# A change to a kernel

A Trainium2 kernel in raw Bass. Each change is traced through the code before it is run; then its result is given, and at the end why.

## The inputs

From the reference program:

~~~python
D_MODEL = 2048
BATCH = 1
SEQ = 256
DEPTH = 1
DEC_BATCH = 8
DEC_SEQ = 8
PAST_LEN = 2048
PAGE_SIZE = 128
RWKV_WIDTH = D_MODEL // 2
HEAD_DIM = 64
N_HEADS = RWKV_WIDTH // HEAD_DIM
POOL_WIDTH = D_MODEL // 2
POOL_WINDOWS = (2, 4, 8, 16)
N_POOL_GROUPS = len(POOL_WINDOWS)
POOL_GROUP = POOL_WIDTH // N_POOL_GROUPS
POOL_BUF = max(POOL_WINDOWS) - 1
PLE_DIM = 256
DECAY_RANK = max(32, int(round(1.8 * D_MODEL ** 0.5 / 32)) * 32)
AAA_RANK = max(32, int(round(1.8 * D_MODEL ** 0.5 / 32)) * 32)
MV_RANK = max(32, int(round(1.3 * D_MODEL ** 0.5 / 32)) * 32)
N_BRANCH = 2
IN_COLS = 4 * RWKV_WIDTH + 2 * POOL_WIDTH + N_BRANCH * D_MODEL
RMS_EPS = 1e-6
GN_EPS = 64e-5
DECAY_SCALE = 0.606531
kernel_name = "rwkv7_pool_gated_hybrid_step"
_drawn_inputs = setup_inputs
def setup_inputs(seed: int = 0) -> dict:
    key = jax.random.key(seed)
    ks = iter(jax.random.split(key, 48))
    nrm = lambda shape, s: jax.random.normal(next(ks), shape, jnp.float32) * s
    uni = lambda shape: jax.random.uniform(next(ks), shape, jnp.float32)
    L, R, P, D = DEPTH, RWKV_WIDTH, POOL_WIDTH, D_MODEL
    return {
        "x_prompt": nrm((BATCH, SEQ, D), 1.0),
        "x_sample": nrm((DEC_BATCH, DEC_SEQ, D), 1.0),
        "state_wkv": nrm((L, DEC_BATCH, N_HEADS, HEAD_DIM, HEAD_DIM), 0.3),
        "state_shift": nrm((L, DEC_BATCH, D), 1.0),
        "state_pool": nrm((L, DEC_BATCH, POOL_BUF, P), 1.0),
        "p_prompt": nrm((L, BATCH, SEQ, PLE_DIM), 1.0),
        "p_sample": nrm((L, DEC_BATCH, DEC_SEQ, PLE_DIM), 1.0),
        "norm_pre": 1.0 + nrm((L, D), 0.05),
        "norm_post": 1.0 + nrm((L, D), 0.05),
        "w_in": nrm((L, D, IN_COLS), D ** -0.5),
        "mu_rkv": uni((L, 3, R)),
        "mu_lora": uni((L, 3, D)),
        "w0": nrm((L, R), 1.0),
        "w1": nrm((L, D, DECAY_RANK), D ** -0.5),
        "w2": nrm((L, DECAY_RANK, R), 0.5 * DECAY_RANK ** -0.5),
        "a0": nrm((L, R), 0.1),
        "a1": nrm((L, D, AAA_RANK), D ** -0.5),
        "a2": nrm((L, AAA_RANK, R), 0.5 * AAA_RANK ** -0.5),
        "v0": nrm((L - 1, R), 0.1),
        "v1": nrm((L - 1, D, MV_RANK), D ** -0.5),
        "v2": nrm((L - 1, MV_RANK, R), 0.5 * MV_RANK ** -0.5),
        "k_k": 0.85 + nrm((L, R), 0.05),
        "k_a": 1.0 + nrm((L, R), 0.05),
        "r_k": nrm((L, R), 0.1),
        "ln_w": 1.0 + nrm((L, R), 0.05),
        "ln_b": nrm((L, R), 0.01),
        "pool_w": nrm((L, N_POOL_GROUPS, POOL_GROUP, POOL_GROUP), POOL_GROUP ** -0.5),
        "pool_scale": 1.0 + nrm((L, P), 0.05),
        "w_branch": nrm((L, N_BRANCH, R, D), R ** -0.5),
        "w_out": nrm((L, D, D), D ** -0.5),
        "w_ple": nrm((L, PLE_DIM, D), PLE_DIM ** -0.5),
        "w_ple_gate": nrm((L, D, D), D ** -0.5),
    }
def setup_inputs(seed=0):
    import zlib
    import numpy as np
    out = dict(_drawn_inputs(seed))
    spreads = {}
    factors = {'k_k': 19.081, 'ln_b': 21.841, 'pool_scale': 2.856, 'ln_w': 4.417}
    for name, (base, spread) in spreads.items():
        noise = np.random.default_rng([zlib.crc32(name.encode()), seed]).standard_normal(out[name].shape)
        drawn = base * np.exp(spread * noise) if base else spread * noise
        out[name] = __import__('jax').numpy.asarray(drawn.astype(out[name].dtype))
    for name, factor in factors.items():
        out[name] = (out[name] * factor).astype(out[name].dtype)
    return out
~~~

## The kernel

This version passes the check below. Parts that the changes do not touch are left out, as marked.

~~~python
from contextlib import ExitStack
import numpy as np
import concourse.bass as bass
from concourse import mybir
F32 = mybir.dt.float32
F32R = mybir.dt.float32r
BF16 = mybir.dt.bfloat16
ALU = mybir.AluOpType
ACT = mybir.ActivationFunctionType
ds = bass.ds
P = 128
D = 2048
# ... lines 13 to 15 left out
HD = 64
# ... lines 17 to 19 left out
T = TP + NB * TB
# ... lines 21 to 23 left out
G = T // C
# ... lines 25 to 59 left out
MU_R, MU_K, MU_V, W0, A0, K_K, K_A, R_K, LN_W, LN_B, OM_R, OM_K, OM_V, OM_KA = range(14)
NPAR, NROW = 14, 10
# ... lines 62 to 64 left out
CF = {}
CM = {}
def _columns(table, *widths):
    at = 0
    for name, width in widths:
# ... lines 70 to 76 stand in the diff
def shape_constants():
    f = np.zeros((P, N_CF), np.float32)
    p = np.arange(P)
    head, row = p // HD, p % HD
    def put(table, arr, name, value):
        a, b = table[name]
        arr[:, a:b] = value.reshape(P, b - a)
    put(CF, f, "ident", np.eye(P))
    put(CF, f, "istk", (row[:, None] == np.arange(HD)[None]))
    same = head[:, None] == head[None]
# ... lines 87 to 92 stand in the diff
    put(CF, f, "batch", (row // TB)[:, None] == np.arange(NB)[None])
    put(CF, f, "eps", np.broadcast_to(np.array([RMS_EPS, GN_EPS]), (P, 2)))
    put(CF, f, "count", np.broadcast_to(np.array([[1.0 / min(t + 1, w) for t in range(16)] for w in WINDOWS]), (P, 4, 16)))
    put(CF, f, "upper", (row % OCT < 4) * 1.0)
    put(CF, f, "lowers", (row % OCT >= 4) * 1.0)
    put(CF, f, "unit", (row % 4)[:, None] == np.arange(4)[None])
    put(CF, f, "octs", (row // OCT)[:, None] == np.arange(C // OCT)[None])
    m = np.zeros((P, N_CM), np.float32)
    s, t = row[:, None, None], np.arange(C)[None, None, :]
    g = np.arange(G)[None, :, None]
    seq = (g < GP) | (s // TB == t // TB)
    put(CM, m, "incl", (s <= t) & seq)
    def level(b):
        inside = (s // (2 * b) == t // (2 * b)) & ((s // b) % 2 == 0) & ((t // b) % 2 == 1)
        return np.broadcast_to(inside, (P, GP, C))
    put(CM, m, "inner", (s // OCT == t // OCT) & (s < t) & seq)
# ... lines 109 to 111 left out
    def diagonal(x):
        x = np.broadcast_to(x, (P, G, C))[:, :, None, :] & (head[:, None, None, None] == np.arange(2)[None, None, :, None])
        return x
    put(CM, m, "strict", diagonal((s < t) & seq))
    put(CM, m, "lower", diagonal((s > t) & seq))
    return f, m
def build(nc, x_prompt, x_sample, state_wkv, state_shift, state_pool, p_prompt, p_sample, norm_pre, norm_post,
# ... lines 119 to 121 left out
    with ExitStack() as ctx:
        base = (nc.sbuf_base + 31) // 32 * 32
        used = {}
        def at(word, name, shape, dt=F32):
            size = int(np.prod(shape[1:])) * (2 if dt == BF16 else 4)
            used[name] = (word, word + (size + 3) // 4)
            return nc.alloc_sbuf_tensor_at(name, list(shape), dt, offset=base + 4 * word)
        class Region:
            def __init__(self, start):
                self.next = start
            def take(self, name, shape, dt=F32):
                t = at(self.next, name, shape, dt)
                self.next = (used[name][1] + 7) // 8 * 8
                return t
# ... lines 136 to 141 stand in the diff
        hl = fixed.take("hl", [P, KT * TS], F32R)
        wraw = fixed.take("wraw", [P, SLOTS, KC * P])
        wh = fixed.take("wh", [P, SLOTS, KC * P], F32R)
        wl = fixed.take("wl", [P, SLOTS, KC * P], F32R)
        ya_start = fixed.next
        yf = fixed.take("yf", [P, PAIRS * T])
        gp = fixed.take("gp", [P, 8, T])
        t1 = fixed.take("t1", [RANK, T])
        la = fixed.take("la", [RANK, T])
        arena = fixed.next
        r1 = Region(arena)
        zsh = r1.take("zsh", [P, T])
        kS = r1.take("kS", [P, T])
        rS = r1.take("rS", [P, T])
        vS = r1.take("vS", [P, T])
        gS = r1.take("gS", [P, T])
        cur_p = r1.take("cur_p", [P, NPAR])
        cur_m = r1.take("cur_m", [P, NPAR])
# ... lines 160 to 164 left out
        dh = at(used["xt"][0], "dh", [P, KT * T])
        ht = r0.take("ht", [P, 2, D])
        xw = at(used["ht"][0], "xw", [P, 4, T])
# ... lines 168 to 172 left out
        lw1 = at(ya_start, "lw1", [P, KT, RANK])
        la1 = at(used["lw1"][1], "la1", [P, KT, RANK])
        junk = at(used["la1"][1], "junk", [P, D])
        assert used["junk"][1] <= used["gp"][1]
# ... lines 177 to 192 left out
        sq = r1.take("sq", [P, T])
# ... lines 194 to 196 left out
        cl = r1.take("cl", [P, T])
        rn = r1.take("rn", [P, T])
        pd = r1.take("pd", [P, T])
        pi = r1.take("pi", [P, T])
        kf = r1.take("kf", [P, T])
        bv = r1.take("bv", [P, T])
        kkn = r1.take("kkn", [P, T])
# ... lines 204 to 207 left out
        ARB = r1.take("ARB", [P, G, C])
        ARK = r1.take("ARK", [P, G, C])
# ... lines 210 to 216 left out
        tails = r1.take("tails", [P, 2, C])
        xpB = at(used["sq"][0], "xpB", [P, NB, C])
        xpK = r1.take("xpK", [P, NB, C])
        so = r1.take("so", [P, NB, C])
# ... lines 221 to 227 stand in the diff
        rows2 = scratch.take("rows2", [P, G, 2, 4])
        quad = scratch.take("quad", [P, G, 4])
        cross = scratch.take("cross", [P, G, 4])
        half_way = scratch.take("half_way", [P, G, 4])
        octo = scratch.take("octo", [P, G, OCT])
        rows4 = scratch.take("rows4", [P, G, 4, 4])
        assert scratch.next <= used["rn"][1]
        parts = at(used["cl"][0], "parts", [P, G, 5, 4])
        rows4b = at(used["parts"][1] + 4, "rows4b", [P, G, 4, 4])
        assert used["rows4b"][1] <= used["cl"][1]
        uS = r1.take("uS", [P, 8, T])
        r2 = Region(used["gS"][1])
# ... lines 240 to 244 left out
        utok = at(used["spt"][0], "utok", [NB * TB + BUF, R])
# ... lines 246 to 251 left out
        ue1 = at(used["ybh"][0], "ue1", [P, 2, EXT])
        ue2 = at((used["ue1"][1] + 7) // 8 * 8, "ue2", [P, 2, EXT])
        assert used["ue2"][1] <= used["ybh"][1]
        ues = (ue, ue1, ue2, ue)
        ytmp = at(used["t1"][0], "ytmp", [P, 2, T])
        mh = at(ya_start, "mh", [P, KT * T], F32R)
        r3 = Region(used["gt"][1])
        ml = r3.take("ml", [P, KT * T], F32R)
        ga = r3.take("ga", [P, 2, T])
        assert r3.next <= used["yah"][0] and r2.next <= used["uS"][0]
        r4 = Region(used["uS"][0])
# ... lines 263 to 266 left out
        o2 = at(used["ybh"][0], "o2", [P, KT * T])
# ... lines 268 to 272 left out
        emb = at(used["ml"][0], "emb", [P, EMB, T])
        wple0 = r4.take("wple0", [P, 7, 2 * P])
        wple1 = at(used["cm"][0], "wple1", [P, 5, 2 * P])
        wple2 = at(used["t1"][0], "wple2", [P, 2, 2 * P])
        assert used["wple1"][1] <= used["cm"][1] and used["wple2"][1] <= used["la"][1]
# ... lines 278 to 283 left out
        assert r5.next <= used["gt"][1]
        g3 = ga
        ytk = at(ya_start, "ytk", [P, 2, 3 * P])
        xt2 = at(used["hh"][0], "xt2", [P, 3, D])
        pt = at(used["xt2"][1], "pt", [P, 3, PLE])
        x1h = at(used["hh"][0], "x1h", [P, KT * T], F32R)
        x1l = at(used["hl"][0], "x1l", [P, KT * T], F32R)
        end = max(b for _, b in used.values())
        room = (nc.sbuf_usable_end if not callable(nc.sbuf_usable_end) else nc.sbuf_usable_end())
        assert base + 4 * end <= room, (base + 4 * end, room)
        assert used["S0n"][0] >= used["xw"][1] and used["S0n"][1] <= used["hT"][0]
        assert used["pt"][1] <= used["hl"][1] and used["la1"][1] <= used["gp"][1]
        acc = [ctx.enter_context(nc.psum_tensor(f"acc{i}", [P, 512], F32)) for i in range(2)]
        B01, B23, B45 = [ctx.enter_context(nc.psum_tensor(f"wide{i}", [P, 1024], F32)) for i in range(3)]
        B = [w[:, 512 * i:512 * (i + 1)] for w in (B01, B23, B45) for i in range(2)]
        sems = {}
        for name in """y_out0 y_out1 root_table lo_ready x_in0 x_in1 x_in2 eout sout const_in rows_in rows2_in lora_in map_in filled
            last_done rows_out cur_p_ready lw2_in s0_in s0d_ready par_done xw_ready xw_used cur_m_ready acc_free vbd_ready
# ... lines 302 to 310 stand in the diff
            s_ps xpb_ready mean_ps mixed pyb_ps ybl_ready mb_ready ml_ready o2_ready x1l_ready g3m yo_ready raw0 raw1
            raw2 raw3 dve_step waits""".split():
            sems[name] = ctx.enter_context(nc.semaphore(name))
        s = sems
        def cfs(name):
            a, b = CF[name]
            return cf[:, a:b]
        def cms(name):
            a, b = CM[name]
            return cm[:, a:b]
        ident, istk, ones2, mean2, meand = [cfs(n) for n in ("ident", "istk", "ones2", "mean2", "meand")]
        def half(q):
            return slice(HD * q, HD * q + HD)
        def grp(t):
            return t[:, :].rearrange("p (g c) -> p g c", g=G)
        def flat(t, g):
            return t[:, g].rearrange("p h c -> p (h c)")
        def tok(g):
# ... lines 329 to 337 left out
        def _(sp):
# ... lines 339 to 351 left out
            sp.dma_start(cf[:, 0:N_CF_FIRST], const_f[:, 0:N_CF_FIRST]).then_inc(s["const_in"], 16)
# ... lines 353 to 407 left out
        def _(pool):
# ... lines 409 to 434 left out
            pool.dma_start(cf[:, N_CF_FIRST:N_CF], const_f[:, N_CF_FIRST:N_CF]).then_inc(s["map_in"], 16)
            pool.dma_start(cm[:, :], const_m).then_inc(s["map_in"], 16)
# ... lines 437 to 451 left out
            pool.wait_ge(s["map_in"], 32)
            def mix(r):
# ... lines 454 to 461 left out
                gp_.tensor_scalar(kf[:, :], aS[:, :], cur_m[:, K_A:K_A + 1], cur_m[:, OM_KA:OM_KA + 1],
                                  ALU.mult, ALU.add).then_inc(s["kf_ready"], 1)
                wait_alone("kf_ready", r * 2 + 1)
                gp_.tensor_tensor(kf[:, :], kf[:, :], kS[:, :], ALU.mult).then_inc(s["kf_ready"], 1)
# ... lines 466 to 468 left out
                gp_.tensor_tensor(aS[:, :], aS[:, :], pi[:, :], ALU.mult).then_inc(s["api_ready"], 1)
# ... lines 470 to 500 left out
            with pool.Fori(1, PAIRS) as q:
# ... lines 502 to 507 left out
                wait_alone("s0t_ready", q * 2)
# ... lines 509 to 514 left out
            pool.wait_ge(s["y_done"], PAIRS)
# ... lines 516 to 525 left out
            pool.dma_start(pw[:, :, :], pool_w[0].rearrange("g (k p) n -> p (g k) n", p=P)).then_inc(s["map_in"], 16)
# ... lines 527 to 543 left out
            for m in range(EMB):
                pool.dma_start(embedding_weights(m).rearrange("p (k n) -> p k n", k=2),
                               wple_v[:, :, m * P:(m + 1) * P]).then_inc(s["map_in"], 16)
        @block.scalar
        def _(act):
            A = nc.scalar
            def split_hi(count, j, rounds):
# ... lines 551 to 554 left out
                A.copy(wh[:, slot, :], wraw[:, slot, :]).then_inc(s["hi_ready"], 1)
# ... lines 556 to 558 left out
            def evac_mixed(mu, bank, used_chunks, last):
# ... lines 560 to 566 left out
                A.mul(zb[:, :, 0], bank[:, T:TS], m).then_inc(s["zsh_ready"], 1)
# ... lines 568 to 576 left out
            for t in range(3):
                n = P if t < 2 else NB * TB
                act.wait_ge(s[f"x_in{t}"], 16 if t < 2 else 32)
                A.activation(junk[0:n, :], xt[0:n, t, :], ACT.Square, accum_out=stat[0:n, t:t + 1]).then_inc(s["x_stat"], 1)
                act.wait_ge(s["x_stat"], 2 * t + 2)
                A.activation(stat[0:n, t:t + 1], stat[0:n, t:t + 1], ACT.Sqrt, scale=1.0 / D,
                             bias=cfs("eps")[0:n, 0:1]).then_inc(s["x_stat"], 1)
            for j in range(2):
                split_hi(0, j, 0)
            for c in range(4):
                act.wait_ge(s["hT_done"], 8 + 2 * (c + 1))
                A.copy(hh[:, 4 * c * TS:4 * (c + 1) * TS], hT[:, 4 * c * TS:4 * (c + 1) * TS]).then_inc(s["hh_done"], 1)
# ... lines 589 to 594 left out
            for j in range(CH_FIRST):
                if j + AHEAD >= SLOTS:
                    ahead(0, 0, j)
                if j == 2:
                    act.wait_ge(s["dh_done"], 4)
                    act.wait_ge(s["last_ps"], 2)
                    A.copy(hlastT[:, 0:P], B[4][0:72, 0:P]).then_inc(s["last_done"], 1)
                    A.copy(hlastT[:, P:2 * P], B[5][0:72, 0:P]).then_inc(s["last_done"], 1)
                if j % 2 == 1 and j < 7:
# ... lines 604 to 611 left out
                    A.mul(zsh[:, 1:TP], bank[:, 0:TP - 1], m)
                    zb = zsh[:, TP:T].rearrange("p (b t) -> p b t", t=TB)
                    A.mul(zb[:, :, 1:TB], bank[:, TP:T].rearrange("p (b t) -> p b t", t=TB)[:, :, 0:TB - 1], m)
                    A.mul(zb[:, :, 0], bank[:, T:TS], m).then_inc(s["zsh_ready"], 1)
# ... lines 616 to 621 stand in the diff
                def out(n):
                    tile_out(q, n)
# ... lines 624 to 629 stand in the diff
                A.activation(sg[:, :], gS[:, :], ACT.Sigmoid).then_inc(s["sg_ready"], 1)
                act.wait_ge(s["kk_max"], r + 1)
                A.activation(rn[:, :], rn[:, :], ACT.Sqrt).then_inc(s["kk_norm"], 1)
                act.wait_ge(s["cum_ready"], r + 1)
                A.activation(pi[:, :], cl[:, :], ACT.Exp, scale=DECAY).then_inc(s["exp_ready"], 1)
                A.activation(pd[:, :], cl[:, :], ACT.Exp, scale=-DECAY).then_inc(s["exp_ready"], 1)
                act.wait_ge(s["cumx_ready"], r + 1)
                A.activation(pm[:, :], pm[:, :], ACT.Exp, scale=-DECAY).then_inc(s["exp_ready"], 1)
                go(1)
                act.wait_ge(s["vt_ps"], r + 1)
                A.copy(VtBD[:, :, :, :].rearrange("p g h c -> p (g h c)"), B45[:, 0:2 * T])
                for h in range(2):
                    A.copy(Vs[half(h)], B45[half(h), 0:2 * T].rearrange("p (g h c) -> p g h c", g=G, h=2)[:, :, h, :]
                           ).then_inc(s["vs_ready"], 1)
                act.wait_ge(s["ah_ready"], r + 1)
                for h in range(2):
                    A.copy(aBD[half(h), :, h, :], ar[half(h), 0, :].rearrange("p (g c) -> p g c", g=G))
                act.wait_ge(s["bh_ready"], r + 1)
                for h in range(2):
                    A.copy(bBD[half(h), :, h, :], grp(bU)[half(h)]).then_inc(s["bbd_ready"], 1)
# ... lines 650 to 652 left out
                act.wait_ge(s["z_ps"], r + 1)
                zp = B45.rearrange("p (b n) -> p b n", b=NB)
                A.copy(Zs[:, 1, :].rearrange("p (b t) -> p b t", t=TB), zp[:, :, TB:2 * TB])
                A.copy(S0D[:, :, :], zp[:, :, 2 * TB:2 * TB + C]).then_inc(s["s0d_ready"], 1)
                for h in range(2):
                    A.copy(ZaBD[half(h), h, :].rearrange("p (b t) -> p b t", t=TB), zp[half(h), :, 0:TB]
                           ).then_inc(s["zabd_ready"], 1)
                out(1)
                act.wait_ge(s["bt_ps"], r + 1)
                A.copy(BtBD[:, :, :, :].rearrange("p g h c -> p (g h c)"), B45[:, 0:2 * TP])
                act.wait_ge(s["kt_ps"], r + 1)
                A.copy(KtBD[:, :, :, :].rearrange("p g h c -> p (g h c)"), B23[:, 0:2 * TP])
# ... lines 665 to 669 left out
                for h in range(2):
                    A.copy(YBD[half(h), :, h, :], Y[half(h)]).then_inc(s["ybd_ready"], 1)
                act.wait_ge(s["tail_ps"], r + 1)
                for h in range(2):
                    A.copy(tails[half(h)], B[5][half(h), 0:4 * C].rearrange("p (n h c) -> p n h c", n=2, h=2)[:, :, h, :]
                           ).then_inc(s["tails_ready"], 1)
                for g in range(GP):
                    if g:
                        act.wait_ge(s["s_ready"], r * GP + g)
                        A.mul(Sd[:, :], Ss[:, g - 1, :], pd[:, C * g + C - 1:C * g + C]).then_inc(s["sd_ready"], 1)
# ... lines 680 to 682 left out
                for h in range(2):
                    A.copy(UBD[half(h), :, h, :], Us[half(h)]).then_inc(s["ubd_ready"], 1)
                act.wait_ge(s["s_ready"], r * GP + GP)
                for h in range(2):
                    A.copy(SBD[half(h), 0:GP - 1, h, :], Ss[half(h), 0:GP - 1, :]).then_inc(s["sbd_ready"], 1)
                for h in range(2):
# ... lines 689 to 699 stand in the diff
                act.wait_ge(s["chunk_used"], q * CH_STEP + (BASE_STEP + 12))
                A.activation(gsig[:, :], acc[1][:, 0:T], ACT.Sigmoid).then_inc(s["gsig_ready"], 1)
            with act.Fori(1, PAIRS) as q:
                mix(q - 1, q)
# ... lines 704 to 706 left out
            def high_y(m):
                act.wait_ge(s["yb_ready"], m + 1)
                A.copy(ybh[:, m * T:(m + 1) * T], ytmp[:, m % 2, :]).then_inc(s["yb_done"], 1)
            early(0)
            act.wait_ge(s["y_done"], PAIRS)
            A.copy(yah[:, :], yf[:, :]).then_inc(s["yah_ready"], 1)
# ... lines 713 to 718 left out
            for j in range(2, 10):
# ... lines 720 to 724 left out
                if j == 3:
                    act.wait_ge(s["utok_ps"], 4)
                    for n in range(2):
                        A.copy(utok[:, 512 * n:512 * (n + 1)], B[4 + n][0:NB * TB + BUF, :]).then_inc(s["utok_ev"], 1)
# ... lines 729 to 735 left out
            for i in range(EARLY):
# ... lines 737 to 739 left out
                A.copy(mh[:, T * i:T * (i + 1)], mm_[:, i % 2, :]).then_inc(s["mh_ready"], 1)
            with act.Fori(EARLY // 2, KT // 2) as n:
                for m in range(2):
# ... lines 743 to 754 left out
                    A.copy(mh[:, ds(n * (2 * T) + m * T, T)], mm_[:, m, :]).then_inc(s["mh_ready"], 1)
            def square_tile(n, m):
# ... lines 757 to 760 left out
                A.activation(sqo[:, m, :], acc[m][:, 0:T], ACT.Square).then_inc(s["so_ready"], 1)
            def turned_tile(u):
                if u < KT:
                    act.wait_ge(s["xT_ps"], u + 1)
                    A.copy(xT[:, T * u:T * (u + 1)], B[u % 4][:, 0:T]).then_inc(s["xT_ready"], 1)
                else:
                    act.wait_ge(s["pT_ps"], u - KT + 1)
                    A.copy(pT[:, u - KT, :], B[4 + u - KT][:, 0:T]).then_inc(s["xT_ready"], 1)
            act.wait_ge(s["chunk_used"], BASE_OUT)
            act.wait_ge(s["ml_ready"], KT)
            A.activation(sqo[:, 0, 0:1], cfs("eps")[:, 0:1], ACT.Sqrt).then_inc(s["root_table"], 1)
# ... lines 772 to 783 left out
            A.activation(sacc[:, :], B[5][:, 0:T], ACT.Sqrt, bias=cfs("eps")[:, 0:1]).then_inc(s["srt"], 1)
            def embedding_out(i):
                act.wait_ge(s["ple_ps"], i + 1)
                A.copy(emb[:, i, :], B[i % 4][:, 0:T]).then_inc(s["emb_done"], 1)
            for i in range(FRONT - 3):
                embedding_out(i)
            for k in range(0, KT, 2):
                act.wait_ge(s["x1b"], k // 2 + 1)
                A.copy(x1h[:, T * k:T * (k + 2)], xT[:, T * k:T * (k + 2)]).then_inc(s["x1h_ready"], 1)
# ... lines 793 to 809 left out
            def token_tile(i, m, stored=None):
# ... lines 811 to 813 left out
                A.copy(ytk[:, m, 0:2 * P], B[2 + m][:, 0:2 * P]).then_inc(s["ytk_ready"], 1)
                A.copy(ytk[0:NB * TB, m, 2 * P:3 * P], B[2 + m][0:NB * TB, 2 * P:3 * P]).then_inc(s["ytk_ready"], 1)
# ... lines 816 to 834 left out
        def _(dve):
# ... lines 836 to 843 left out
            def tile_out(q, n):
# ... lines 845 to 850 left out
                if n < 3 and not (isinstance(q, int) and q == PAIRS):
                    dve.wait_ge(s["zsh_ready"], q * 3 + n + 1)
                    V.scalar_tensor_tensor((kS, rS, vS)[n][:, :], bank, cur_p[:, (OM_K, OM_R, OM_V)[n]:(OM_K, OM_R, OM_V)[n] + 1],
                                           zsh[:, :], ALU.mult, ALU.add).then_inc(s["acc_free"], 1)
                elif n < 4:
                    V.tensor_copy((kS, rS, vS, gS)[n][:, :], bank).then_inc(s["acc_free"], 1)
                else:
# ... lines 858 to 861 left out
                    else:
                        dve.wait_ge(s["gsig_ready"], q)
                        V.tensor_tensor(t[:, where], bank, gsig[:, :], ALU.mult).then_inc(s["acc_free"], 1)
            def row_parameters():
# ... lines 866 to 868 left out
                V.tensor_scalar(par[:, OM_R * PAIRS:(OM_V + 1) * PAIRS], par[:, 0:3 * PAIRS], -1.0, 1.0,
                                ALU.mult, ALU.add).then_inc(s["par_done"], 1)
                V.tensor_scalar(par[:, OM_KA * PAIRS:(OM_KA + 1) * PAIRS], par[:, K_A * PAIRS:(K_A + 1) * PAIRS], -1.0, 1.0,
                                ALU.mult, ALU.add).then_inc(s["par_done"], 1)
# ... lines 873 to 904 left out
            for c in range(4):
                dve.wait_ge(s["hh_done"], c + 1)
                V.tensor_tensor(hl[:, 4 * c * TS:4 * (c + 1) * TS], hT[:, 4 * c * TS:4 * (c + 1) * TS],
                                hh[:, 4 * c * TS:4 * (c + 1) * TS].bitcast(F32), ALU.subtract).then_inc(s["h_split"], 1)
# ... lines 909 to 919 left out
            V.tensor_tensor(dhv[:, :, 1:TP], hTv[:, :, 0:TP - 1], hTv[:, :, 1:TP], ALU.subtract).then_inc(s["dh_done"], 1)
            for b in range(NB):
                a = TP + TB * b
                V.tensor_tensor(dhv[:, :, a + 1:a + TB], hTv[:, :, a:a + TB - 1], hTv[:, :, a + 1:a + TB],
                                ALU.subtract).then_inc(s["dh_done"], 1)
            V.tensor_tensor(dhv[:, :, TP:T:TB], hTv[:, :, T:TS], hTv[:, :, TP:T:TB], ALU.subtract).then_inc(s["dh_done"], 1)
            dve.wait_ge(s["dh_done"], 4 + NB + 3)
            split_lo(0, 3)
            for j in range(CH_FIRST):
                if j + AHEAD >= SLOTS:
                    ahead(0, j)
                for k in MAP_TILES[j]:
                    for m, mu in enumerate((MUW, MUA)):
                        n = 2 * k + m
                        if n >= 4:
                            dve.wait_ge(s["xw_used"], n - 3)
                        V.scalar_tensor_tensor(xw[:, n % 4, :], dhv[:, k, :], par2[:, mu + k:mu + k + 1], hTv[:, k, 0:T],
                                               ALU.mult, ALU.add).then_inc(s["xw_ready"], 1)
                if j % 2 == 1:
                    tile_out(0, j // 2)
            dve.wait_ge(s["map_in"], 32)
            V.tensor_copy(terms[:, :, 1, :], cfs("unit").unsqueeze(1).to_broadcast([P, G, 4])).then_inc(s["base_step"], 1)
            def quad_row(k):
                return [4 * (i // 4) + k for i in range(32)]
            def oct_row(k):
                return [OCT * (i // OCT) + k for i in range(32)]
            def mix(r, q):
                def go(j):
                    ahead(q * CH_STEP + BASE_STEP, j)
                def out(n):
                    tile_out(q, n)
                go(0)
# ... lines 952 to 957 stand in the diff
                V.tensor_tensor_scan(cl[:, :], cfs("segment"), pm[:, :], 0.0, ALU.mult, ALU.add).then_inc(s["cum_ready"], 1)
                dve.wait_ge(s["cum_ready"], r + 1)
                V.tensor_tensor(pm[:, :], cl[:, :], pm[:, :], ALU.subtract).then_inc(s["cumx_ready"], 1)
                dve.wait_ge(s["kk_norm"], r + 1)
                V.reciprocal(rn[:, :], rn[:, :]).then_inc(s["kk_rn"], 1)
                dve.wait_ge(s["cur_m_ready"], r + 1)
                dve.wait_ge(s["kf_ready"], r * 2 + 2)
                V.scalar_tensor_tensor(sq[:, :], rS[:, :], cur_m[:, R_K:R_K + 1], kf[:, :], ALU.mult, ALU.mult
                                       ).then_inc(s["rk_ready"], 1)
                dve.wait_ge(s["kk_rn"], r + 1)
                V.scalar_tensor_tensor(kkn[:, :], kS[:, :], cur_m[:, K_K:K_K + 1], rn[:, :], ALU.mult, ALU.mult
# ... lines 969 to 971 left out
                V.scalar_tensor_tensor(ar[:, 0, :], kkn[:, :], -1.0, pm[:, :], ALU.mult, ALU.mult).then_inc(s["ah_ready"], 1)
                dve.wait_ge(s["api_ready"], r + 1)
                V.tensor_tensor(bU[:, :], kkn[:, :], aS[:, :], ALU.mult).then_inc(s["bh_ready"], 1)
                V.tensor_tensor(ar[:, 1, :], rS[:, :], pd[:, :], ALU.mult).then_inc(s["rh_ready"], 1)
                dve.wait_ge(s["ah_ready"], r + 1)
# ... lines 977 to 987 left out
                V.tensor_tensor(Tm[:, :, :], sb[:, :, 0, :], cms("inner").rearrange("p (g c) -> p g c", g=G), ALU.mult
# ... lines 989 to 1000 left out
                V.tensor_scalar(cross[:, :, :], inner[:, :, 4:8], cfs("upper"), None, ALU.mult).then_inc(s["base_step"], 1)
# ... lines 1002 to 1022 left out
                V.tensor_scalar(octo[:, :, 0:4], quad[:, :, :], cfs("upper"), None, ALU.mult).then_inc(s["base_step"], 1)
                for k in range(4):
                    V.stream_shuffle(rows4[:, :, k, :], quad[:, :, :], oct_row(4 + k)).then_inc(s["base_step"], 1)
                V.tensor_scalar(parts[:, :, 4, :], quad[:, :, :], cfs("lowers"), None, ALU.mult).then_inc(s["base_step"], 1)
# ... lines 1027 to 1030 left out
                V.tensor_reduce(half_way[:, :, :], parts[:, :, 0:4, :].rearrange("p g k j -> p g j k"), mybir.AxisListType.X,
                                ALU.add).then_inc(s["base_step"], 1)
# ... lines 1033 to 1040 left out
                V.tensor_reduce(octo[:, :, 4:8], parts[:, :, :, :].rearrange("p g k j -> p g j k"), mybir.AxisListType.X,
                                ALU.add).then_inc(s["base_step"], 1)
# ... lines 1043 to 1053 left out
                for n in range(LEVELS):
# ... lines 1055 to 1063 left out
                    V.tensor_tensor(Yf, B[1][:, 0:TP], Yf, ALU.add).then_inc(s["y_ready"], 1)
                go(4 + LEVELS)
                for g in range(GP):
# ... lines 1067 to 1075 left out
                    decay = pd[:, C * g + C - 1:C * g + C]
                    if g == 0:
                        V.tensor_scalar(Ss[:, 0, :], B[0][:, 0:C], decay, None, ALU.mult).then_inc(s["s_ready"], 1)
                    else:
                        dve.wait_ge(s["sd_ready"], r * (GP - 1) + g)
                        V.scalar_tensor_tensor(Ss[:, g, :], B[0][:, 0:C], decay, Sd[:, :], ALU.mult, ALU.add).then_inc(s["s_ready"], 1)
                    if g in (1, 3):
                        go(8 + g // 2)
                    if g == 2:
                        out(3)
                dve.wait_ge(s["tails_ready"], r * 2 + 2)
                V.tensor_tensor(xpB[:, :, :], tails[:, 0, :].unsqueeze(1).to_broadcast([P, NB, C]),
# ... lines 1088 to 1095 stand in the diff
                                S0D[:, :, :].rearrange("p b c -> p (b c)"), ALU.add).then_inc(s["send_ready"], 1)
                go(11)
# ... lines 1098 to 1104 stand in the diff
                dve.wait_ge(s["sgs_ready"], r + 1)
                V.tensor_tensor(yf[:, ds(r * T, T)], dO[:, :], sg[:, :], ALU.mult).then_inc(s["y_done"], 1)
                out(5)
            dve.wait_ge(s["filled"], 2 + 8)
            with dve.Fori(1, PAIRS) as q:
# ... lines 1110 to 1115 left out
            count = cfs("count").rearrange("p (g t) -> p g t", t=16)
            steps = 3
            def window(g, pause=None, between=None):
# ... lines 1119 to 1127 left out
                for n in range(g + 1):
# ... lines 1129 to 1134 left out
                    V.tensor_tensor(dst[:, :, 2 * h - 1:E], src[:, :, 2 * h - 1:E], src[:, :, h - 1:E - h], ALU.add
# ... lines 1136 to 1143 left out
                V.tensor_tensor(u[:, :, 0:16], head[:, :, :], u[:, :, 0:16], ALU.subtract).then_inc(s["mixed"], 1)
                V.scalar_tensor_tensor(u[:, :, 16:TP], src[:, :, BUF + 16:BUF + TP], 1.0 / w, u[:, :, 16:TP],
                                       ALU.mult, ALU.subtract).then_inc(s["mixed"], 1)
                for k in range(2):
                    us = u[:, k, TP:T].rearrange("p (b t) -> p b t", b=NB)
                    V.scalar_tensor_tensor(us, src[:, k, BUF + TP:E].rearrange("p (b t) -> p b t", b=NB)[:, :, BUF:BUF + TB],
                                           1.0 / w, us, ALU.mult, ALU.subtract).then_inc(s["mixed"], 1)
            def lower_y(m):
                dve.wait_ge(s["yb_done"], m + 1)
                V.tensor_tensor(ybl[:, m * T:(m + 1) * T], ytmp[:, m % 2, :], ybh[:, m * T:(m + 1) * T].bitcast(F32),
                                ALU.subtract).then_inc(s["ybl_ready"], 1)
# ... lines 1155 to 1167 left out
            dve.wait_ge(s["yah_ready"], 1)
            V.tensor_tensor(yal[:, :], yf[:, :], yah[:, :].bitcast(F32), ALU.subtract).then_inc(s["yal_ready"], 1)
# ... lines 1170 to 1187 left out
            def early_merge(i):
# ... lines 1189 to 1193 left out
                V.tensor_tensor(mm_[:, i % 2, :], sa, sb_, ALU.add).then_inc(s["m_ready"], 1)
                dve.wait_ge(s["mh_ready"], i + 1)
                V.tensor_tensor(ml[:, T * i:T * (i + 1)], mm_[:, i % 2, :], mh[:, T * i:T * (i + 1)].bitcast(F32),
                                ALU.subtract).then_inc(s["ml_ready"], 1)
# ... lines 1198 to 1204 left out
            with dve.Fori(EARLY // 2, KT // 2) as n:
                for m in range(2):
# ... lines 1207 to 1215 left out
                    V.tensor_tensor(mm_[:, m, :], ga[:, m, :], gb[:, m, :], ALU.add).then_inc(s["m_ready"], 1)
                    dve.wait_ge(s["mh_ready"], i + 1)
                    V.tensor_tensor(ml[:, ds(n * (2 * T) + m * T, T)], mm_[:, m, :],
                                    mh[:, ds(n * (2 * T) + m * T, T)].bitcast(F32), ALU.subtract).then_inc(s["ml_ready"], 1)
            def out_tile(n, m, first=False):
# ... lines 1221 to 1228 left out
                else:
                    dve.wait_ge(s["sacc_ready"], i)
                    V.tensor_tensor(sacc[:, :], sacc[:, :], sqo[:, m, :], ALU.add).then_inc(s["sacc_ready"], 1)
# ... lines 1232 to 1248 left out
            def summed(k):
                dve.wait_ge(s["x1a"], k // 2 + 1)
                dve.wait_ge(s["xT_ready"], k + 2)
                V.tensor_tensor(wide(xT, k), wide(xT, k), wide(o2, k), ALU.add).then_inc(s["x1b"], 1)
            def lower_part(k):
                dve.wait_ge(s["x1h_ready"], k // 2 + 1)
                V.tensor_tensor(wide(x1l, k), wide(xT, k), wide(x1h, k).bitcast(F32), ALU.subtract).then_inc(s["x1l_ready"], 1)
# ... lines 1256 to 1263 left out
            def gate_tile(n, m, first=False, last=False):
# ... lines 1265 to 1275 left out
                V.tensor_tensor(yo[:, m, :], g3[:, m, :], xT[:, ds(n * (2 * T) + m * T, T)], ALU.add).then_inc(s["yo_ready"], 1)
# ... lines 1277 to 1285 left out
        def _(pe):
            M = nc.tensor
# ... lines 1288 to 1325 left out
            class Stream:
                def __init__(self, q):
                    self.q, self.at = q, 0
                def advance(self, n):
                    q = self.q
                    first = isinstance(q, int) and q == 0
                    for _ in range(n):
# ... lines 1333 to 1338 left out
                        self.at += 1
            first = Stream(0)
            for c in range(4):
# ... lines 1342 to 1346 left out
                for k in range(4):
                    w, a = slice(P * k, P * (k + 1)), slice(TS * k, TS * (k + 1))
                    M.matmul(acc[0][:, 0:TS], wh[:, 0, w], hh[:, a], start=k == 0, stop=False)
                    M.matmul(acc[0][:, 0:TS], wh[:, 0, w], hl[:, a], start=False, stop=False)
                pe.wait_ge(s["lo_ready"], 1)
                for k in range(4):
                    w, a = slice(P * k, P * (k + 1)), slice(TS * k, TS * (k + 1))
                    M.matmul(acc[0][:, 0:TS], wl[:, 0, w], hh[:, a], start=False, stop=False)
                first.at = 4
            for j in range(1, CH_FIRST):
# ... lines 1357 to 1362 left out
                    transpose(B[5][0:72, 0:P], hlast[:, 72:144]).then_inc(s["last_ps"], 1)
                    pe.wait_ge(s["lora_in"], 32)
                for n in [2 * k + m for k in MAP_TILES[j] for m in range(2)]:
                    k = n // 2
                    pe.wait_ge(s["xw_ready"], n + 1)
# ... lines 1368 to 1374 stand in the diff
                pe.wait_ge(s["lw2_in"], r * 32 + 32)
                pe.wait_ge(s["act_start"], 2)
# ... lines 1377 to 1384 stand in the diff
                    last = transpose(B45[:, P * g:P * (g + 1)], flat(vBD, g))
                last.then_inc(s["vt_ps"], 1)
                st.advance(AFTER["values"])
                pe.wait_ge(s["rk_ready"], r + 1)
                M.matmul(B[3][:, 0:T], ones2, sq[:, :], start=True, stop=True).then_inc(s["rk_ps"], 1)
# ... lines 1390 to 1393 left out
                pe.wait_ge(s["s0t_ready"], r * 2 + 2)
                for b in range(NB):
                    last = M.matmul(B45[:, P * b:P * b + 2 * TB + C], S0T[:, b, :], zr[:, b, :], start=True, stop=True)
                last.then_inc(s["z_ps"], 1)
                pe.wait_ge(s["bbd_ready"], r * 2 + 2)
                pe.wait_ge(s["kbd_ready"], r * 2 + 2)
                for g in range(G):
                    last = M.matmul(B01[:, P * g:P * (g + 1)].rearrange("p (a c) -> p a c", a=2), flat(bBD, g),
# ... lines 1402 to 1404 left out
                for g in range(G):
                    last = M.matmul(B23[:, P * g:P * (g + 1)].rearrange("p (a c) -> p a c", a=2), flat(kBD, g),
                                    ar[:, :, tok(g)], start=True, stop=True)
                last.then_inc(s["score_ps"], 1)
                pe.wait_ge(s["zabd_ready"], r * 2 + 2)
                for g in range(G):
                    last = M.matmul(B[4][:, tok(g)], flat(aBD, g), bU[:, tok(g)], start=True, stop=True)
# ... lines 1412 to 1426 left out
                def update(n):
# ... lines 1428 to 1442 left out
                for g in range(GP):
                    M.matmul(B[2][:, 0:C], flat(AKBD, g), Vs[:, g, :], start=True, stop=g == 0)
                    if g == 0:
                        M.matmul(B[2][:, C:2 * C], flat(AKBD, G - 1), Vs[:, G - 1, :], start=True, stop=False)
                        last = M.matmul(B[2][:, C:2 * C], ZaBD[:, :, :].rearrange("p h c -> p (h c)"), istk, start=False, stop=True)
                    else:
                        pe.wait_ge(s["s_ready"], r * GP + g)
                        last = M.matmul(B[2][:, 0:C], flat(aBD, g), Ss[:, g - 1, :], start=False, stop=True)
                    last.then_inc(s["rhs_ps"], 1)
                    st.advance(AFTER["chain_rhs"])
# ... lines 1453 to 1455 left out
                    last = M.matmul(B[3][:, 0:C], flat(YBD, g), RHS[:, 0, :], start=True, stop=True)
                    if g == 0:
                        last = M.matmul(B[3][:, C:2 * C], flat(YBD, G - 1), RHS[:, 1, :], start=True, stop=True)
                    last.then_inc(s["u_ps"], 1)
                    st.advance(AFTER["chain_u"])
                    M.matmul(B[0][:, 0:C], flat(KtBD, g), Vs[:, g, :], start=True, stop=False)
                    pe.wait_ge(s["u_ready"], r * GP + g + 1)
                    M.matmul(B[0][:, 0:C], flat(BtBD, g), Us[:, g, :], start=False, stop=True).then_inc(s["s_ps"], 1)
                    st.advance(AFTER["chain_state"] if g < GP - 1 else AFTER["chain_end"])
                pe.wait_ge(s["ubd_ready"], r * 2 + 2)
                for g in range(G):
                    if g == 1:
                        pe.wait_ge(s["sbd_ready"], r * 2 + 2)
                    o = B[4][:, tok(g)]
                    M.matmul(o, flat(VtBD, g), ARK[:, g, :], start=True, stop=False)
                    if g == G - 1:
                        M.matmul(o, ident, Zs[:, 1, :], start=False, stop=False)
                    elif g:
                        M.matmul(o, flat(SBD, g - 1), ar[:, 1, tok(g)], start=False, stop=False)
                    last = M.matmul(o, flat(UBD, g), ARB[:, g, :], start=False, stop=True)
                last.then_inc(s["o_ps"], 1)
                pe.wait_ge(s["endbd_ready"], r * 2 + 2)
                transpose(B[0][:, 0:P], EndBD[:, :, :].rearrange("p h c -> p (h c)")).then_inc(s["end_ps"], 1)
                for name in ("xpb_ready", "xpk_ready"):
                    pe.wait_ge(s[name], r + 1)
# ... lines 1481 to 1493 stand in the diff
            def last_rows():
                pe.wait_ge(s["acc_free"], ACC_ALL)
                for k in range(8):
                    last = transpose(B[4 + k // 4][0:NB * TB + BUF, P * (k % 4):P * (k % 4 + 1)], uS[:, k, TP - BUF:T])
# ... lines 1498 to 1507 left out
            def pool_map(m):
# ... lines 1509 to 1511 left out
                for k in range(2):
                    last = M.matmul(B[2 + m % 2][:, 0:T], pw[:, m // 2 * 2 + k, P * (m % 2):P * (m % 2) + P],
# ... lines 1514 to 1531 left out
            pe.wait_ge(s["map_in"], 48)
# ... lines 1533 to 1590 left out
            M.matmul(B[5][:, 0:T], meand, sacc[:, :], start=True, stop=True).then_inc(s["ssq_ps"], 1)
# ... lines 1592 to 1612 left out
            pe.wait_ge(s["map_in"], 16 * (3 + EMB))
# ... lines 1614 to 1657 left out
~~~

## The check

Each version is built for the chip and then run in the instruction-level simulator with its race detector on. The run must end, and the outputs must be finite and agree with the reference within bounds. A version can fail by a data race, a semaphore race, a deadlock, NaN or inf, wrong values, a read of memory that it has not written, or a refusal by the build. The simulator fills memory that was never written with NaN and refuses most reads of bytes that still belong to an earlier tile. The race detector takes semaphore waits and drains, with what follows from them, as order. Queue order serves between TensorE's matmuls and transposes, except in the row-tile case below; on another engine it does not order a compute instruction's write after an earlier compute instruction's read, whatever the distance. It also counts as data races, when nothing orders them, two engines on one PSUM bank and 32-partition quadrant, reads included; two matmuls from different row tiles of one tiling mode into one bank and quadrant; and two Pool instructions in which different Q7 cores both read or both write the same 16 partitions, the cores being counted from each operand's start partition. A wait on an engine's compute instruction covers its earlier compute instructions. Most reads of SBUF or PSUM bytes last written under another tensor's name are refused, padding included.

## Change 1, to the kernel above

~~~diff
--- before.py
+++ after.py
@@ -70,7 +70,7 @@
         table[name] = (at, at + width)
         at += width
     return at
-N_CF = _columns(CF, ("ident", P), ("eps", 2), ("istk", HD), ("ones2", P), ("mean2", P), ("meand", P), ("segment", T),
+N_CF = _columns(CF, ("ident", P), ("eps", 2), ("istk", HD), ("pad", 6), ("ones2", P), ("mean2", P), ("meand", P), ("dev2", P), ("segment", T),
                 ("batch", NB), ("count", 4 * 16), ("upper", 1), ("lowers", 1), ("unit", 4), ("octs", OCT))
 N_CF_FIRST = CF["eps"][1]
 N_CM = _columns(CM, ("inner", T), ("incl", T), ("strict", 2 * T), ("lower", 2 * T), ("level", LEVELS * TP))
@@ -87,6 +87,7 @@
     put(CF, f, "ones2", same * 1.0)
     put(CF, f, "mean2", same / HD)
     put(CF, f, "meand", np.full((P, P), 1.0 / D))
+    put(CF, f, "dev2", np.eye(P) - same / HD)
     tok = np.arange(T)
     first = np.where(tok < TP, tok % C == 0, tok % TB == 0)
     put(CF, f, "segment", np.broadcast_to(1.0 - first, (P, T)))
@@ -136,6 +137,7 @@
         fixed = Region(0)
         cf = fixed.take("cf", [P, N_CF])
         cm = fixed.take("cm", [P, N_CM], BF16)
+        ones_r, mean_r, dev_r = [at(used["cf"][0] + CF[n][0], n + "_r", [P, P], F32R) for n in ("ones2", "mean2", "dev2")]
         par = fixed.take("par", [P, NPAR * PAIRS])
         par2 = fixed.take("par2", [P, NPAR2])
         hh = fixed.take("hh", [P, KT * TS], F32R)
@@ -221,7 +223,13 @@
         zr = at(used["Y"][0], "zr", [P, NB, 2 * TB + C])
         assert used["zr"][1] <= used["Tm"][1]
         eo = r1.take("eo", [P, P])
-        O_s, dO, dsq, sd, gsig = cl, pd, pi, kf, rn
+        keys_h = at(used["ARB"][0], "keys_h", [P, T], F32R)
+        keys_l = at(used["ARK"][0], "keys_l", [P, T], F32R)
+        O_h = at(used["cl"][0], "O_h", [P, T], F32R)
+        O_l = at(used["kkn"][0], "O_l", [P, T], F32R)
+        dsq_h = at(used["rn"][0], "dsq_h", [P, T], F32R)
+        dsq_l = at(used["kf"][0], "dsq_l", [P, T], F32R)
+        dO, dsq, sd, gsig = pd, pi, kf, rn
         terms = r1.take("terms", [P, G, 5, 4])
         scratch = Region(used["rn"][0])
         inner = scratch.take("inner", [P, G, OCT])
@@ -302,9 +310,9 @@
             a_ready kf_ready sg_ready sgs_ready exp_ready api_ready kbd_ready bbd_ready tail_ready dpl_ready
             tails_ready xpk_ready end_ready send_ready lora2_ps yal_ready pool_in utok_ev chunk_used x2_in
             xT_ready x1a x1b ytk_ready ple_ps hi_ready zsh_ready hT_ps x_stat hT_done hh_done dh_done last_ps act_start
-            s0t_ready ksq_ready decay_in kk_max kk_norm cum_ready cumx_ready ah_ready bh_ready z_ps zabd_ready vt_ps
+            s0t_ready ksq_ready ksq_lo sum_lo decay_in kk_max kk_norm cum_ready cumx_ready ah_ready bh_ready z_ps zabd_ready vt_ps
             vs_ready bt_ps y_ready ybd_ready x_ready base_step kt_ps tail_ps s_ready sd_ready endbd_ready
-            sbd_ready ubd_ready end_ps o_ps o_ready send_ps dev_ready dsq_ready var_ps sd_done y_done yah_ready
+            sbd_ready ubd_ready end_ps o_ps o_ready send_ps dsq_ready var_ps sd_done y_done yah_ready
             gsig_ready yb_ready gates_ready yb_done utok_ps sb_ready m_ready mh_ready so_ready xT_ps pT_ps emb_done sacc_ready ssq_ps srt
             x1h_ready g3_ready yt_ps par_ready chain h_rows h_split kk_ps kk_rn rk_ready kkn_ready rh_ready rk_ps
             bv_ready score_ps ark_ready t_ps t_ready m_ps rhs_ps rhs_ready u_ps u_ready
@@ -616,6 +624,9 @@
             act.wait_ge(s["xw_used"], 2 * KT)
             A.activation(t1[:, :], B[0][0:RANK, 0:T], ACT.Tanh).then_inc(s["act_start"], 1)
             A.copy(la[:, :], B[1][0:RANK, 0:T]).then_inc(s["act_start"], 1)
+            act.wait_ge(s["map_in"], 32)
+            for n, t in (("ones2", ones_r), ("mean2", mean_r), ("dev2", dev_r)):
+                A.copy(t[:, :], cfs(n)).then_inc(s["act_start"], 1)
             def mix(r, q):
                 def go(j):
                     ahead(q * CH_STEP + BASE_STEP, q * (CH_STEP // SLOTS) + BASE_STEP // SLOTS, j)
@@ -624,6 +635,8 @@
                 go(0)
                 act.wait_ge(s["cur_m_ready"], r + 1)
                 A.activation(sq[:, :], kS[:, :], ACT.Square, scale=cur_m[:, K_K:K_K + 1]).then_inc(s["ksq_ready"], 1)
+                act.wait_ge(s["ksq_ready"], r * 2 + 1)
+                A.copy(keys_h[:, :], sq[:, :]).then_inc(s["ksq_ready"], 1)
                 act.wait_ge(s["lora2_ps"], r + 1)
                 A.activation(pm[:, :], B[0][:, 0:T], ACT.Sigmoid, bias=cur_m[:, W0:W0 + 1]).then_inc(s["decay_in"], 1)
                 A.activation(aS[:, :], B[1][:, 0:T], ACT.Sigmoid, bias=cur_m[:, A0:A0 + 1]).then_inc(s["a_ready"], 1)
@@ -689,11 +702,13 @@
                     A.copy(EndBD[half(h), h, :], Ss[half(h), GP - 1, :]).then_inc(s["endbd_ready"], 1)
                 go(10)
                 act.wait_ge(s["o_ps"], r + 1)
-                A.copy(O_s[:, :], B[4][:, 0:T]).then_inc(s["o_ready"], 1)
+                A.copy(O_h[:, :], B[4][:, 0:T]).then_inc(s["o_ready"], 1)
                 act.wait_ge(s["end_ps"], r + 1)
                 A.copy(eo[:, :], B[0][:, 0:P]).then_inc(s["end_ready"], 1)
-                act.wait_ge(s["dev_ready"], r + 1)
-                A.activation(dsq[:, :], dO[:, :], ACT.Square).then_inc(s["dsq_ready"], 1)
+                act.wait_ge(s["mean_ps"], r + 1)
+                A.activation(dsq[:, :], B[5][:, 0:T], ACT.Square).then_inc(s["dsq_ready"], 1)
+                act.wait_ge(s["dsq_ready"], r * 2 + 1)
+                A.copy(dsq_h[:, :], dsq[:, :]).then_inc(s["dsq_ready"], 1)
                 go(11)
                 act.wait_ge(s["var_ps"], r + 1)
                 A.activation(sd[:, :], B[2][:, 0:T], ACT.Sqrt, bias=cfs("eps")[:, 1:2]).then_inc(s["sd_done"], 1)
@@ -952,6 +967,8 @@
                 dve.wait_ge(s["s0_in"], r * 128 + 128)
                 for h in range(2):
                     V.transpose(S0T[half(h), :, half(h)], S0n[half(h), :, :]).then_inc(s["s0t_ready"], 1)
+                dve.wait_ge(s["ksq_ready"], r * 2 + 2)
+                V.tensor_tensor(keys_l[:, :], sq[:, :], keys_h[:, :].bitcast(F32), ALU.subtract).then_inc(s["ksq_lo"], 1)
                 dve.wait_ge(s["kk_ps"], r + 1)
                 V.tensor_scalar(rn[:, :], B[2][:, 0:T], 1e-24, None, ALU.max).then_inc(s["kk_max"], 1)
                 dve.wait_ge(s["decay_in"], r + 1)
@@ -1088,8 +1105,10 @@
                                 cfs("batch").unsqueeze(2).to_broadcast([P, NB, C]), ALU.mult).then_inc(s["xpb_ready"], 1)
                 go(10)
                 out(4)
-                dve.wait_ge(s["mean_ps"], r + 1)
-                V.tensor_tensor(dO[:, :], O_s[:, :], B[5][:, 0:T], ALU.subtract).then_inc(s["dev_ready"], 1)
+                dve.wait_ge(s["o_ready"], r + 1)
+                V.tensor_tensor(O_l[:, :], B[4][:, 0:T], O_h[:, :].bitcast(F32), ALU.subtract).then_inc(s["sum_lo"], 1)
+                dve.wait_ge(s["dsq_ready"], r * 2 + 2)
+                V.tensor_tensor(dsq_l[:, :], dsq[:, :], dsq_h[:, :].bitcast(F32), ALU.subtract).then_inc(s["sum_lo"], 1)
                 dve.wait_ge(s["send_ps"], r + 1)
                 dve.wait_ge(s["s0d_ready"], r + 1)
                 V.tensor_tensor(so[:, :, :].rearrange("p b c -> p (b c)"), B[3][:, :],
@@ -1098,7 +1117,7 @@
                 dve.wait_ge(s["sd_done"], r + 1)
                 V.reciprocal(sd[:, :], sd[:, :]).then_inc(s["dve_step"], 1)
                 dve.wait_ge(s["dve_step"], r * 3 + 1)
-                V.scalar_tensor_tensor(dO[:, :], dO[:, :], cur_m[:, LN_W:LN_W + 1], sd[:, :], ALU.mult, ALU.mult).then_inc(s["dve_step"], 1)
+                V.scalar_tensor_tensor(dO[:, :], B[5][:, 0:T], cur_m[:, LN_W:LN_W + 1], sd[:, :], ALU.mult, ALU.mult).then_inc(s["dve_step"], 1)
                 dve.wait_ge(s["dve_step"], r * 3 + 2)
                 V.scalar_tensor_tensor(dO[:, :], dO[:, :], cur_m[:, LN_B:LN_B + 1], bv[:, :], ALU.add, ALU.add).then_inc(s["dve_step"], 1)
                 dve.wait_ge(s["dve_step"], r * 3 + 3)
@@ -1368,7 +1387,7 @@
                     M.matmul(B[n % 2][0:RANK, 0:T], (lw1, la1)[n % 2][:, k, :], xw[:, n % 4, :],
                              start=k == 0, stop=k == KT - 1).then_inc(s["xw_used"], 1)
             AFTER = dict(maps=13, key_norm=6, values=4, bonus=9, scores=8, keys=2, product=3,
-                         update=2, chain_rhs=2, chain_u=2, chain_state=1, mean=4, chain_end=3, inner=6)
+                         update=2, chain_rhs=2, chain_u=2, chain_state=1, mean=6, chain_end=3, inner=6)
             def mix(r, q):
                 st = Stream(q)
                 pe.wait_ge(s["last_done"], 2)
@@ -1377,8 +1396,9 @@
                 M.matmul(B[0][:, 0:T], lw2[:, :], t1[:, :], start=True, stop=True)
                 M.matmul(B[1][:, 0:T], la2[:, :], la[:, :], start=True, stop=True).then_inc(s["lora2_ps"], 1)
                 st.advance(AFTER["maps"])
-                pe.wait_ge(s["ksq_ready"], r + 1)
-                M.matmul(B[2][:, 0:T], ones2, sq[:, :], start=True, stop=True).then_inc(s["kk_ps"], 1)
+                pe.wait_ge(s["ksq_lo"], r + 1)
+                M.matmul(B[2][:, 0:T], ones_r[:, :], keys_h[:, :], start=True, stop=False)
+                M.matmul(B[2][:, 0:T], ones_r[:, :], keys_l[:, :], start=False, stop=True).then_inc(s["kk_ps"], 1)
                 st.advance(AFTER["key_norm"])
                 pe.wait_ge(s["vbd_ready"], r * 2 + 2)
                 for g in range(G):
@@ -1481,13 +1501,16 @@
                 M.matmul(B[3][:, :], flat(UBD, G - 1), xpB[:, :, :].rearrange("p b c -> p (b c)"), start=True, stop=False)
                 M.matmul(B[3][:, :], flat(VtBD, G - 1), xpK[:, :, :].rearrange("p b c -> p (b c)"), start=False, stop=True
                          ).then_inc(s["send_ps"], 1)
-                pe.wait_ge(s["o_ready"], r + 1)
-                M.matmul(B[5][:, 0:T], mean2, O_s[:, :], start=True, stop=True).then_inc(s["mean_ps"], 1)
+                pe.wait_ge(s["sum_lo"], r * 2 + 1)
+                M.matmul(B[5][:, 0:T], dev_r[:, :], O_h[:, :], start=True, stop=False)
+                M.matmul(B[5][:, 0:T], dev_r[:, :], O_l[:, :], start=False, stop=True).then_inc(s["mean_ps"], 1)
                 st.advance(AFTER["mean"])
-                pe.wait_ge(s["dsq_ready"], r + 1)
-                M.matmul(B[2][:, 0:T], mean2, dsq[:, :], start=True, stop=True).then_inc(s["var_ps"], 1)
+                pe.wait_ge(s["sum_lo"], r * 2 + 2)
+                M.matmul(B[2][:, 0:T], mean_r[:, :], dsq_h[:, :], start=True, stop=False)
+                M.matmul(B[2][:, 0:T], mean_r[:, :], dsq_l[:, :], start=False, stop=True).then_inc(s["var_ps"], 1)
                 st.advance(TILES_STEP * KT - st.at)
             pe.wait_ge(s["map_in"], 32)
+            pe.wait_ge(s["act_start"], 5)
             with pe.Fori(1, PAIRS) as q:
                 mix(q - 1, q)
             mix(PAIRS - 1, PAIRS)
~~~

### Trace

1. The diff, in order.
 - Constants: `("pad", 6)` goes in after `istk`, `dev2` after `meand`, and `put` fills `dev2` with I minus the head mean.
 - `ones_r`, `mean_r`, `dev_r`: F32R tensors placed with `at` over the columns `ones2`, `mean2`, `dev2` of `cf`.
 - New overlays: `keys_h` on ARB, `keys_l` on ARK, `O_h` on cl, `O_l` on kkn, `dsq_h` on rn, `dsq_l` on kf. `O_s` goes.
 - Semaphores: `ksq_lo` and `sum_lo` come, `dev_ready` goes. `ksq_ready` and `dsq_ready` count two a round.
 - ACT: three copies into the overlays (`act_start` 3 to 5), then `keys_h`, `O_h`, `dsq` from B[5], and `dsq_h`.
 - DVE: `keys_l`, `O_l`, `dsq_l`; the final scaling reads B[5].
 - PE: the key norm, the deviation and the variance become two F32R matmuls each; `mean` goes from 4 to 6; a wait on `act_start` 5.

2. Alignment and columns. `ident` takes words 0 to 127, `eps` 128 to 129, `istk` 130 to 193, `pad` 194 to 199, so `ones2` starts at word 200, which is byte 800 = 25 * 32. The next two P blocks keep that alignment. The pad columns come in by DMA as zeros, since `f` starts from `np.zeros`. `N_CF_FIRST` is `CF["eps"][1]`, still 130. Growth is 134 words per partition, 536 bytes; the total cannot be formed from the printed lines.

3. Are the ACT copies into the constants ordered? `act.wait_ge(s["map_in"], 32)` covers the two Pool-queue DMAs printed for `cf[:, N_CF_FIRST:N_CF]` and `cm`. Each copy then reads `cfs(n)` under the name `cf` and writes the same addresses under `ones2_r`, `mean2_r` or `dev2_r`. The values 1, 1/64 and 63/64 need few mantissa bits. PE waits `act_start` 5 before its loop: two from the LoRA outputs plus three from the copies. That order holds.

4. Who reads these columns after the copies, and under which name? `ident, istk, ones2, mean2, meand = [cfs(n) ...]` are all views of `cf`.
 - Key norm: now `ones_r[:, :]`, the new name.
 - Mean: now `dev_r`. Variance: now `mean_r`.
 - Bonus: the printed, unchanged lines are `pe.wait_ge(s["rk_ready"], r + 1)` and `M.matmul(B[3][:, 0:T], ones2, sq[:, :], start=True, stop=True)`. Here `ones2` is still `cf[:, 200:328]`.
 The last writer of those bytes is `A.copy(t[:, :], cfs(n))` with `t = ones_r`, a separate tensor named `ones2_r`. PE has waited for `act_start` 5, so the copy has always finished before any bonus matmul. Does anything rewrite the columns under `cf` in between? The only printed writes to `cf` are the two constant loads, and the copy waits for the second of them. The values are equal, yet the check refuses most reads of bytes last written under another tensor's name, a plain matmul's among them. In the first round (q = 1, r = 0) this read meets that rule.

5. Does PE reach that matmul at r = 0? `lora2_ps` comes from the two LoRA matmuls. Then `ksq_lo` must be 1: ACT raises `ksq_ready` to 1 with the Square, waits 2r+1 = 1, copies into `keys_h` and raises it to 2; DVE waits 2r+2 = 2, writes `keys_l` and raises `ksq_lo`. At r = 1 the values are 3, 4 and 2; at r = PAIRS-1 they are 2*PAIRS-1, 2*PAIRS and PAIRS. The two matmuls read `keys_h` and `keys_l` under the names just written. `kk_ps` releases DVE to `kk_max`, ACT to the root, and DVE through `kk_rn` and `kf_ready` to the write of `sq` that raises `rk_ready`. Nothing in the changed waits forms a cycle before the bonus.

6. Do the key overlays collide with the previous round? `keys_h` overwrites ARB, which the output matmuls read; ACT passed `o_ps` at r before this write at r+1, which orders it. `keys_l` overwrites ARK, and its DVE writer waits on that ACT copy, so the same chain serves. ARB and ARK are used again at scores, behind PE's key norm; their writers are left out.

7. The group-norm tail. `O_h` is copied from B[4] after `o_ps`, and DVE reads B[4] after `o_ready`, so the two readers do not overlap on the bank. PE waits `sum_lo` 2r+1, writes B[5] and raises `mean_ps`; ACT squares B[5], raises `dsq_ready` to 2r+1, then 2r+2 after the copy; DVE waits 2r+2 and raises `sum_lo` to 2r+2; PE forms the variance. At r = 0 that gives 1, 2, 2, and at r = 1 it gives 3, 4, 4. ACT's `sd` (kf) overwrites `dsq_l` only after `var_ps`, and `gsig` (rn) overwrites `dsq_h` later still.

8. Could the later DVE read of B[5] meet a PE write? The scaling `V.scalar_tensor_tensor(dO[:, :], B[5][:, 0:T], ...)` follows `sd_done`. PE's next B45 write is the value transposes of the following round, after its wait for `ksq_lo` r+2 in this round's numbering, a later DVE instruction; a wait covers that engine's earlier instructions. After the last round, `last_rows` waits `acc_free` at `ACC_ALL`; a last increment from `out(5)` comes after the scaling on DVE. One PSUM input per VectorE instruction agrees with the Trainium skill's PSUM page, which says a second would read as zeros.

9. Can `mean=6` stall PE? The advance comes after `mean_ps`, so ACT and DVE can finish the square and its low part, DVE reaches `go(11)`, and ACT its own `go(11)`. The remaining count is absorbed by `TILES_STEP * KT - st.at`. The lines of `advance` are left out; no cycle shows.

10. Weighing. The value splits, the new counts and the bank order close. What remains is the bonus matmul of step 4, which reads `ones2` through `cf` after `ones2_r` has taken those bytes. The `act_start` wait makes it certain on every schedule, in the first round, before the changed tail runs. The forecast is a refused read of bytes that belong to another tensor.

Verdict before the run: it reads memory that it has not written, or goes out of bounds (chance of passing: 10 in 100).

### Result

The version read memory that it had not written, or went out of bounds.

~~~text
RuntimeError: Attempt to read data for sbuf tensor cf_49 (id: 6) accessed memory that's potentially conflicting with
  - ones2_r_51 (line 129, 
~~~

## Trying a fix

Step 4 found it: `cf_49` is the reader, through `ones2` in the bonus matmul; `ones2_r_51` is the overlay made on line 129, where the message is cut. The bonus needs the same fp32 ones under the new owner's name: `ones_r` bitcast to F32.

~~~diff
--- before.py
+++ after.py
@@ -1407,5 +1407,5 @@
                 st.advance(AFTER["values"])
                 pe.wait_ge(s["rk_ready"], r + 1)
-                M.matmul(B[3][:, 0:T], ones2, sq[:, :], start=True, stop=True).then_inc(s["rk_ps"], 1)
+                M.matmul(B[3][:, 0:T], ones_r[:, :].bitcast(F32), sq[:, :], start=True, stop=True).then_inc(s["rk_ps"], 1)
                 st.advance(AFTER["bonus"])
                 pe.wait_ge(s["vs_ready"], r * 2 + 2)
~~~

The bonus now reads the bytes under the name that wrote them, after `act_start` 5, and the ones stay exact, so it remains a plain F32 matmul. `mean2` has no printed reader left beyond its copy; `meand` lies outside the overlays. No count or space changes. The risk is a fault in the later, not yet run group-norm tail, or a left-out reader of the old constants. Chance of passing: 80 in 100.

The patched version passed the check.

The run confirms the bonus matmul as the refused reader. The patch only quiets the check: the matmul reads the same words as plain F32, in the same order, with the same ones and zeros. It gives up nothing; the overlay and the change stay, and the bonus is still one F32 product. No other printed line needs the same mend. The patched version was not run on a chip.

## Why change 1 failed

The deciding rule is the check's: most reads of bytes last written under another tensor's name are refused, a plain matmul's among them, equal values or not. Before the change no printed line wrote the `ones2` columns under another name, so `cf` owned them and the same bonus line passed.

By the code the copy puts 1.0 and 0.0 back over 1.0 and 0.0, before the read, so a chip would likely be unharmed (not run).

The trace in hindsight. Step 4 decided it, by listing the unchanged `ones2` reader against the new `A.copy` and finding PE's wait making the copy always earlier. Recounted: `ones2` starts at word 128 + 2 + 64 + 6 = 200, byte 800 = 25 * 32; `cf` itself grows by 6 + 128 = 134 words, 536 bytes, while what follows it moves by a multiple of 8 words, since `take` rounds up, which step 2 left out; `act_start` reaches 2 + 3 = 5. Step 9 rested on the left-out body of `advance`, and step 6 on left-out writers of ARB and ARK. The failing run settles only the name conflict. The patched version leaves the splits, all the overlays and `mean=6` as they were, so its pass supports steps 6 to 9 in the simulator.

To carry over. When a new tensor name is laid over bytes of an older tensor and written, list every reader of the old name over those bytes that comes after the write, unchanged lines included; equal values do not satisfy this check.
